# S5 setup: moving the discretised A coefficients to DRAM through TensorE transposes and their copy out of PSUM

A Trainium2 kernel in Tile, reviewed for correctness before it was run.

## The reference

~~~python
import math
import jax, jax.numpy as jnp
from jax import lax
import numpy as np
D_MODEL = 4096
BATCH = 1
SEQ = 256
DEPTH = 2
N_MEM = 256
REC_WIDTH = 3 * D_MODEL // 4
XA_HEADS = 4
XA_HEAD_DIM = D_MODEL // (4 * XA_HEADS)
XA_WIDTH = XA_HEADS * XA_HEAD_DIM
IN_WIDTH = 2 * REC_WIDTH + 2 * XA_WIDTH
MIX_WIDTH = REC_WIDTH + XA_WIDTH
S5_GROUP = 16
S5_GROUPS = REC_WIDTH // S5_GROUP
S5_STATE = 64
S5_DT_MIN = 1e-3
S5_DT_MAX = 1e-1
LRU_BLOCK = 256
LRU_BLOCKS = REC_WIDTH // LRU_BLOCK
LRU_C = 8.0
CONV_W = 4
N_MIXERS = 2
N_A = (DEPTH + 1) // 2
N_B = DEPTH // 2
EPS = 1e-6
kernel_name = 'hybrid_s5_rglru_memxattn_sandwich'
def rmsnorm(x, g):
    xf = x.astype(jnp.float32)
    y = xf * lax.rsqrt(jnp.mean(xf * xf, axis=-1, keepdims=True) + EPS) * g.astype(jnp.float32)
    return y.astype(x.dtype)
def s5_mixer(u, lam_re, lam_im, log_step, b_re, b_im, c_re, c_im, d_skip, w_glu, b_glu):
    bsz, L, _ = u.shape
    f32 = jnp.float32
    uf = u.astype(f32).reshape(bsz, L, S5_GROUPS, S5_GROUP)
    lr = jnp.minimum(lam_re.astype(f32), -1e-4)
    li = lam_im.astype(f32)
    dt = jnp.exp(log_step.astype(f32))[:, None]
    mag = jnp.exp(lr * dt)
    ab_re = mag * jnp.cos(li * dt)
    ab_im = mag * jnp.sin(li * dt)
    den = lr * lr + li * li
    nr = ab_re - 1.0
    ni = ab_im
    coef_re = (nr * lr + ni * li) / den
    coef_im = (ni * lr - nr * li) / den
    br = b_re.astype(f32)
    bi = b_im.astype(f32)
    bb_re = coef_re[..., None] * br - coef_im[..., None] * bi
    bb_im = coef_re[..., None] * bi + coef_im[..., None] * br
    x_re = jnp.einsum('blgc,gpc->lbgp', uf, bb_re)
    x_im = jnp.einsum('blgc,gpc->lbgp', uf, bb_im)
    a_re = jnp.broadcast_to(ab_re, (L,) + ab_re.shape)
    a_im = jnp.broadcast_to(ab_im, (L,) + ab_im.shape)
    def combine(e1, e2):
        a1r, a1i, b1r, b1i = e1
        a2r, a2i, b2r, b2i = e2
        ar = a1r * a2r - a1i * a2i
        ai = a1r * a2i + a1i * a2r
        a2r_b = a2r[:, None]
        a2i_b = a2i[:, None]
        new_br = a2r_b * b1r - a2i_b * b1i + b2r
        new_bi = a2r_b * b1i + a2i_b * b1r + b2i
        return ar, ai, new_br, new_bi
    _, _, s_re, s_im = lax.associative_scan(combine, (a_re, a_im, x_re, x_im), axis=0)
    y = (jnp.einsum('lbgp,gcp->blgc', s_re, c_re.astype(f32))
         - jnp.einsum('lbgp,gcp->blgc', s_im, c_im.astype(f32)))
    y = y.reshape(bsz, L, REC_WIDTH) + d_skip.astype(f32) * uf.reshape(bsz, L, REC_WIDTH)
    g = jax.nn.gelu(y)
    out = g * jax.nn.sigmoid(g @ w_glu.astype(f32) + b_glu.astype(f32))
    return out.astype(u.dtype)
def rglru_mixer(u, conv_w, conv_b, w_a, b_a, w_x, b_x, lam):
    bsz, L, E = u.shape
    f32 = jnp.float32
    xc = lax.conv_general_dilated(
        u, conv_w.reshape(CONV_W, 1, E).astype(u.dtype),
        window_strides=(1,), padding=[(CONV_W - 1, 0)],
        dimension_numbers=('NWC', 'WIO', 'NWC'), feature_group_count=E) + conv_b
    xb = xc.reshape(bsz, L, LRU_BLOCKS, LRU_BLOCK)
    r = jax.nn.sigmoid((jnp.einsum('blhi,hij->blhj', xb, w_a) + b_a).astype(f32)).reshape(bsz, L, E)
    ig = jax.nn.sigmoid((jnp.einsum('blhi,hij->blhj', xb, w_x) + b_x).astype(f32)).reshape(bsz, L, E)
    log_a = -LRU_C * r * jax.nn.softplus(-lam.astype(f32))
    a = jnp.exp(log_a)
    mult = jnp.sqrt(-jnp.expm1(2.0 * log_a))
    mult = jnp.where((jnp.arange(L) == 0)[None, :, None], 1.0, mult)
    bt = mult * (ig * xc.astype(f32))
    def step(h, ab):
        a_t, b_t = ab
        h = a_t * h + b_t
        return h, h
    h0 = jnp.zeros((bsz, E), f32)
    _, hs = lax.scan(step, h0, (jnp.swapaxes(a, 0, 1), jnp.swapaxes(bt, 0, 1)))
    return jnp.swapaxes(hs, 0, 1).astype(u.dtype)
def memory_attention(q, mem_n, w_kv):
    bsz, L, _ = q.shape
    kv = mem_n @ w_kv
    k, v = jnp.split(kv, 2, axis=-1)
    qh = q.reshape(bsz, L, XA_HEADS, XA_HEAD_DIM)
    kh = k.reshape(bsz, N_MEM, XA_HEADS, XA_HEAD_DIM)
    vh = v.reshape(bsz, N_MEM, XA_HEADS, XA_HEAD_DIM)
    s = jnp.einsum('blhd,bnhd->bhln', qh, kh).astype(jnp.float32) * (XA_HEAD_DIM ** -0.5)
    p = jax.nn.softmax(s, axis=-1).astype(vh.dtype)
    o = jnp.einsum('bhln,bnhd->blhd', p, vh)
    return o.reshape(bsz, L, XA_WIDTH)
def setup_inputs(seed: int = 0) -> dict:
    key = jax.random.key(seed)
    ks = iter(jax.random.split(key, 40))
    f32 = jnp.float32
    def nrm(shape, scale):
        return scale * jax.random.normal(next(ks), shape, f32)
    x = nrm((BATCH, SEQ, D_MODEL), 1.0)
    mem = nrm((BATCH, N_MEM, D_MODEL), 1.0)
    w_in = nrm((DEPTH, D_MODEL, IN_WIDTH), D_MODEL ** -0.5)
    w_kv = nrm((DEPTH, D_MODEL, 2 * XA_WIDTH), D_MODEL ** -0.5)
    w_out = nrm((DEPTH, MIX_WIDTH, D_MODEL), MIX_WIDTH ** -0.5)
    pre_norm = 1.0 + nrm((DEPTH, D_MODEL), 0.02)
    post_norm = 1.0 + nrm((DEPTH, D_MODEL), 0.02)
    mem_norm = 1.0 + nrm((DEPTH, D_MODEL), 0.02)
    n_idx = jnp.arange(S5_STATE, dtype=f32)
    s5_lam_re = -0.5 + nrm((N_A, S5_GROUPS, S5_STATE), 0.01)
    s5_lam_im = math.pi * n_idx + nrm((N_A, S5_GROUPS, S5_STATE), 0.01)
    s5_log_step = jax.random.uniform(next(ks), (N_A, S5_GROUPS), f32,
                                     minval=math.log(S5_DT_MIN), maxval=math.log(S5_DT_MAX))
    s5_b_re = nrm((N_A, S5_GROUPS, S5_STATE, S5_GROUP), (2 * S5_GROUP) ** -0.5)
    s5_b_im = nrm((N_A, S5_GROUPS, S5_STATE, S5_GROUP), (2 * S5_GROUP) ** -0.5)
    s5_c_re = nrm((N_A, S5_GROUPS, S5_GROUP, S5_STATE), (2 * S5_STATE) ** -0.5)
    s5_c_im = nrm((N_A, S5_GROUPS, S5_GROUP, S5_STATE), (2 * S5_STATE) ** -0.5)
    s5_d = nrm((N_A, REC_WIDTH), 1.0)
    s5_w_glu = nrm((N_A, REC_WIDTH, REC_WIDTH), REC_WIDTH ** -0.5)
    s5_b_glu = nrm((N_A, REC_WIDTH), 0.01)
    lru_conv_w = nrm((N_B, CONV_W, REC_WIDTH), CONV_W ** -0.5)
    lru_conv_b = nrm((N_B, REC_WIDTH), 0.01)
    lru_w_a = nrm((N_B, LRU_BLOCKS, LRU_BLOCK, LRU_BLOCK), LRU_BLOCK ** -0.5)
    lru_b_a = nrm((N_B, LRU_BLOCKS, LRU_BLOCK), 0.01)
    lru_w_x = nrm((N_B, LRU_BLOCKS, LRU_BLOCK, LRU_BLOCK), LRU_BLOCK ** -0.5)
    lru_b_x = nrm((N_B, LRU_BLOCKS, LRU_BLOCK), 0.01)
    a_pow = jax.random.uniform(next(ks), (N_B, REC_WIDTH), f32, minval=0.9, maxval=0.999)
    a0 = a_pow ** (1.0 / LRU_C)
    lru_lam = jnp.log(a0) - jnp.log1p(-a0)
    return {'x': x, 'mem': mem, 'w_in': w_in, 'w_kv': w_kv, 'w_out': w_out,
            'pre_norm': pre_norm, 'post_norm': post_norm, 'mem_norm': mem_norm,
            's5_lam_re': s5_lam_re, 's5_lam_im': s5_lam_im, 's5_log_step': s5_log_step,
            's5_b_re': s5_b_re, 's5_b_im': s5_b_im, 's5_c_re': s5_c_re, 's5_c_im': s5_c_im,
            's5_d': s5_d, 's5_w_glu': s5_w_glu, 's5_b_glu': s5_b_glu,
            'lru_conv_w': lru_conv_w, 'lru_conv_b': lru_conv_b, 'lru_w_a': lru_w_a, 'lru_b_a': lru_b_a,
            'lru_w_x': lru_w_x, 'lru_b_x': lru_b_x, 'lru_lam': lru_lam}
def reference(x, mem, w_in, w_kv, w_out, pre_norm, post_norm, mem_norm,
              s5_lam_re, s5_lam_im, s5_log_step, s5_b_re, s5_b_im, s5_c_re, s5_c_im,
              s5_d, s5_w_glu, s5_b_glu,
              lru_conv_w, lru_conv_b, lru_w_a, lru_b_a, lru_w_x, lru_b_x, lru_lam):
    h = x
    for i in range(DEPTH):
        hn = rmsnorm(h, pre_norm[i])
        proj = hn @ w_in[i]
        u, gate, q, q_gate = jnp.split(
            proj, [REC_WIDTH, 2 * REC_WIDTH, 2 * REC_WIDTH + XA_WIDTH], axis=-1)
        if i % N_MIXERS == 0:
            j = i // N_MIXERS
            y = s5_mixer(u, s5_lam_re[j], s5_lam_im[j], s5_log_step[j], s5_b_re[j], s5_b_im[j],
                         s5_c_re[j], s5_c_im[j], s5_d[j], s5_w_glu[j], s5_b_glu[j])
        else:
            j = i // N_MIXERS
            y = rglru_mixer(u, lru_conv_w[j], lru_conv_b[j], lru_w_a[j], lru_b_a[j],
                            lru_w_x[j], lru_b_x[j], lru_lam[j])
        m = memory_attention(q, rmsnorm(mem, mem_norm[i]), w_kv[i])
        mixed = jnp.concatenate([y * jax.nn.silu(gate), m * jax.nn.silu(q_gate)], axis=-1)
        out = mixed @ w_out[i]
        h = h + rmsnorm(out, post_norm[i])
    return h
_drawn_inputs = setup_inputs
def setup_inputs(seed=0):
    import zlib
    import numpy as np
    out = dict(_drawn_inputs(seed))
    spreads = {}
    factors = {'post_norm': 2.718,
     'mem_norm': 8.0,
     's5_lam_re': 200.0,
     's5_b_glu': 64.0,
     'lru_b_a': 200.0,
     'lru_b_x': 64.0,
     's5_lam_im': 64.0,
     's5_log_step': 64.0,
     's5_b_re': 64.0,
     's5_b_im': 64.0,
     's5_c_re': 64.0,
     's5_c_im': 64.0,
     'lru_conv_b': 7.975}
    for name, (base, spread) in spreads.items():
        noise = np.random.default_rng([zlib.crc32(name.encode()), seed]).standard_normal(out[name].shape)
        drawn = base * np.exp(spread * noise) if base else spread * noise
        out[name] = __import__('jax').numpy.asarray(drawn.astype(out[name].dtype))
    for name, factor in factors.items():
        out[name] = (out[name] * factor).astype(out[name].dtype)
    return out
~~~

## The kernel before

This version produced NaN or inf:

~~~text
NonfiniteError: psa_1560 has 8192 nan elements, 25%
~~~

Parts that the change does not touch are left out, as marked.

~~~python
from collections import deque
from contextlib import ExitStack
import numpy as np
import concourse.bass as bass
import concourse.tile as tile
from concourse import mybir
from concourse._compat import with_exitstack
from concourse.masks import make_identity
F32 = mybir.dt.float32
F32R = mybir.dt.float32r
I32 = mybir.dt.int32
AF = mybir.ActivationFunctionType
ALU = mybir.AluOpType
PSUM = bass.MemoryType.PSUM
DRAM = bass.MemoryType.DRAM
D = 4096
T = 256
E = 3072
XA = 1024
EPS = 1e-6
KD = D // 128
KE = E // 128
KX = XA // 128
NT = 96
L4 = 4
TQ = T // L4
MAGIC = 12582912.0
SM = {}
# ... lines 29 to 33 left out
SM_W = _o
SHAPE = {"n8": (8, 1), "n2": (2, 4), "n4": (4, 2), "w2": (2, 4), "v": (4, 2)}
def blocks(nm, form=None, n=0):
    return ([(0, n, form)] if form else []) + [(n, nm - n, "w2")]
FORMS = {"u0": [(0, 8, "n8"), (8, 4, "n2"), (12, KE - 12, "w2")], "g0": blocks(KE), "gq0": blocks(KX), "q0": blocks(KX),
# ... lines 39 to 46 left out
class Trunk:
# ... lines 48 to 92 left out
    def act(self, out, a, f=AF.Identity, **kw):
        self.act_t += 0.86 * size(out) + 110
        self.nc.scalar.activation(out=out, in_=a, func=f, **kw)
    def acopy(self, out, a):
        self.act_t += 0.86 * size(out) + 110
        self.nc.scalar.copy(out=out, in_=a)
    def mm(self, out, lhsT, rhs, start, stop, cost):
        self.pe_t += cost
        self.nc.tensor.matmul(out, lhsT=lhsT, rhs=rhs, start=start, stop=stop)
    def dma(self, out, in_):
        out, in_ = (a.bitcast(F32) if a.dtype == F32R else a for a in (out, in_))
# ... lines 104 to 111 left out
    def setup(self):
        tc, ctx = self.tc, self.ctx
        P = lambda name, bufs, **kw: ctx.enter_context(tc.tile_pool(name=name, bufs=bufs, **kw))
# ... lines 115 to 124 left out
        self.pm = self.ps_m.tile([128, 2, T], F32, name="pm")
        self.dram = P("dram", 1, space=DRAM)
        dt = lambda n, s, d=F32: self.dram.tile(s, d, name=n, tag=n)
        self.uF = dt("uF", [KE, 128, T])
        self.aD = dt("aD", [NT, 2, 2, 64])
        self.bD = dt("bD", [3, 128, KE, 2, 64])
        self.gF = dt("gF", [KE, 128, T])
# ... lines 132 to 140 left out
        self.sm = c.tile([128, SM_W], F32, name="sm")
        self.ones = c.tile([128, 128], F32, name="ones")
        self.ident = c.tile([128, 128], F32, name="ident")
        self.n4sp = c.tile([128, KE], F32, name="n4sp")
        self.acc = c.tile([128, 2, T], F32, name="acc")
        self.rbx = c.tile([128, T], F32, name="rbx")
        self.rbm = c.tile([128, T], F32, name="rbm")
        self.colm = c.tile([128, 2], F32, name="colm")
        self.nc.vector.memset(self.ones, 1.0)
        make_identity(self.nc, self.ident)
    def small(self, name, i, n=1):
        o = SM[name][0] + i
        return self.sm[:, o:o + n]
    def acc_square(self, src, first):
        sq = self.stp.tile([128, 2, T], F32, name="sq", tag="sq", bufs=1)
# ... lines 156 to 160 left out
    def rstd(self, rb, col, when, then=None):
# ... lines 162 to 170 left out
        def s1():
            v = self.stp.tile([128, 8], F32, name="nv", tag="nv", bufs=2)
# ... lines 173 to 176 left out
        def s2():
# ... lines 178 to 183 left out
            dg = self.ev.tile([128, T], F32, name="dg", tag="e1")
            st["dg"] = dg
            for n in range(2):
                self.ts(dg[:, n * 128:n * 128 + 128], self.ident, col[:, n:n + 1], ALU.mult)
        def s3():
            ps = self.pm[:, 0, :]
# ... lines 190 to 200 left out
    def prep(self, src, gain, layer, dst, ks, square=False, last=False, rb=None, col=None):
        st = self.stp.tile([128, 2, T], F32, name="st", tag="st")
# ... lines 203 to 242 left out
    def load_w(self, i):
# ... lines 244 to 246 left out
        raw = self.wraw.tile([128, 1024], F32, name="raw", tag="raw")
        self.dma(raw, s["w"][s["idx"]])
        s["raw"] = raw
    def split_w(self, i):
# ... lines 251 to 255 left out
        for h in range(2):
            hi = self.whi.tile([128, 512], F32R, name="hi", tag="hi")
            lo = self.wlo.tile([128, 512], F32R, name="lo", tag="lo")
            s["hi"].append(hi)
            s["lo"].append(lo)
            self.acopy(hi, raw[:, h * 512:h * 512 + 512])
            np_ = 2 if self.fine else 1
            for j in range(np_):
# ... lines 264 to 268 left out
    def mm_step(self, i):
# ... lines 270 to 274 left out
        X = s["operand"]()
        grp, mc, kc, form = s["grp"], s["mc"], s["kc"], s["form"]
        wide = form == "w2"
        if s["kg"] == 0:
            n = 2 if form == "v" else mc if wide else mc // 2
            grp["acc"] = [self.ps_acc.tile([128, 2, T], F32, name="acc", tag="acc") for _ in range(n)]
# ... lines 281 to 314 left out
    def evacuate(self, s, acc):
# ... lines 316 to 319 left out
        elif s["form"] == "w2":
            t = self.ev.tile([128, 2, T], F32, name="e0", tag="e0", bufs=1)
            for m in range(mc):
                self.at(self.step + 1 + (0 if s["whole"] else 2 * m), lambda m=m: self.acopy(t[:, m, :], acc[m][:, 1, :]))
            def add(m):
                self.add(t[:, m, :], t[:, m, :], acc[m][:, 0, :])
# ... lines 326 to 381 left out
    def e(self, tag, dt=F32):
        return self.ev.tile([128, T], dt, name=tag, tag=tag)
# ... lines 384 to 391 left out
    def ev_silu(self, dst):
        def f(m, ps):
            g, sg = self.e("e1"), self.e("e2")
            o = self.ev.tile([128, T], F32, name="e3", tag="e3", bufs=2)
# ... lines 396 to 406 left out
    def ev_v(self, dst, tag="sq"):
        def f(half, n, ps):
            o = self.stp.tile([128, 2, T], F32, name=tag, tag=tag, bufs=1 if tag == "sq" else 2).rearrange("p a b -> p (a b)")
# ... lines 410 to 412 left out
    def put_mixed(self, X, k, y):
        self.acopy(X[:, 0, k, :], y)
        self.at(self.step + 1, lambda: self.sub(X[:, 1, k, :], y, X[:, 0, k, :].bitcast(F32)))
    def ev_glu(self, m, ps):
        st = self.stp.tile([128, 2, T], F32, name="st", tag="st")
# ... lines 418 to 426 left out
    def ev_out(self, layer, m, accs, i, out, last):
        ps = accs[i]
        sq = self.stp.tile([128, 2, T], F32, name="sq", tag="sq", bufs=1)
# ... lines 430 to 453 left out
    def boundary_begin(self):
        self.bdctx = ExitStack()
        self.bd = self.bdctx.enter_context(self.tc.tile_pool(name="bd", bufs=3))
        self.bdl = {}
    def boundary_load(self, c):
        if c >= KD // 2:
            return
        o = self.bd.tile([128, 2, T], F32, name="bo", tag="bo", bufs=2)
        for j in range(2):
            self.dma(o[:, j, :], self.og[2 * c + j])
        self.bdl[c] = o
    def boundary(self):
        self.B = self.big.tile([128, 2, KD, T], F32R, name="Bhn", tag="B")
        rb = self.rbx.unsqueeze(1).to_broadcast([128, 2, T])
        for c in range(KD // 2):
            r = {}
            def f0(c=c, r=r):
                o = self.bdl.pop(c)
                h = self.bd.tile([128, 2, T], F32, name="bh", tag="bh", bufs=4)
                r["h"] = h
                self.mul(h, o, rb)
                self.nc.gpsimd.dma_start(out=h, in_=self.I["x"][2 * c:2 * c + 2].rearrange("k p t -> p k t"),
                                         accum_op=ALU.add)
                self.boundary_load(c + 2)
            def f1(c=c, r=r):
                for j in range(2):
                    k = 2 * c + j
                    self.act(self.B[:, 0, k, :], r["h"][:, j, :], AF.Identity, scale=self.small("pre", KD + k))
                r["sq"] = self.bd.tile([128, 2, T], F32, name="bs", tag="bs", bufs=1)
                self.act(r["sq"], r["h"], AF.Square)
            def f2(c=c, r=r):
                h = r["h"]
                for j in range(2):
                    k = 2 * c + j
                    self.stt(self.B[:, 1, k, :], h[:, j, :], self.small("pre", KD + k),
                             self.B[:, 0, k, :].bitcast(F32), ALU.mult, ALU.subtract)
                if c == 0:
                    self.vcopy(self.acc, r["sq"])
                else:
                    self.add(self.acc, self.acc, r["sq"])
                for j in range(2):
                    self.dma(self.h1[2 * c + j], h[:, j, :])
                if c == KD // 2 - 1:
                    self.rstd(self.rbx2, self.colm2, self.step + 1, then=self.set_rb)
            w = self.step + 1 + 5 * c // 2
            self.at(w, f0)
            self.at(w + 2, f1)
            self.at(w + 3, f2)
    def set_rb(self):
        self.rbx = self.rbx2
        self.bdctx.close()
        self.lru_begin()
    def ev_g1(self, m, ps):
        st = self.stp.tile([128, 2, T], F32, name="st", tag="st")
        self.dma(st[:, 0, :], self.hs[m])
        g, sg = self.e("e1"), self.e("e2")
        self.mul(g, ps, self.rbx)
        self.act(sg, g, AF.Sigmoid)
        def b():
            self.mul(g, g, sg)
            self.mul(g, g, st[:, 0, :])
            self.put_mixed(self.A, m, g)
        self.at(self.step + 1, b)
    def ev_out1(self, m, accs, i):
        if m == 0:
            self.fin = self.big.tile([128, 2, KD, T], F32, name="Bfin", tag="B")
        def out(k, ps, g):
            self.act(self.fin[:, 0, k, :], ps, AF.Identity, scale=g)
            self.dma(self.fin[:, 1, k, :], self.h1[k])
        self.ev_out(1, m, accs, i, out, lambda: self.rstd(None, self.colm2, self.step, then=self.final))
    def final(self):
        k0 = 0
        for c, n in enumerate((4, 4, 4, 4, 4, 4, 4, 2, 2)):
            k = slice(k0, k0 + n)
            k0 += n
            rb = self.pm[:, 0, :].unsqueeze(1).to_broadcast([128, n, T])
            o, h = self.fin[:, 0, k, :], self.fin[:, 1, k, :]
            self.mul(o, o, rb)
            if c in (0, 2, 3, 5):
                self.nc.gpsimd.tensor_tensor(out=o, in0=o, in1=h, op=ALU.add)
            else:
                self.add(o, o, h)
            q = self.nc.scalar if c % 2 else self.nc.sync
            q.dma_start(out=self.out[k].rearrange("k p t -> p k t"), in_=o)
    def poly(self, p, x, cs):
        self.ts(p, x, cs[0], ALU.mult, cs[1], ALU.add)
        for i, c in enumerate(cs[2:]):
            self.mul(p, p, x)
            self.fill()
            self.ts(p, p, c, ALU.add)
            self.fill()
            if i % 2:
                yield
    def exp_gen(self, y, x, t):
        k, r, p, z, ki = t
        self.ts(y, x, -104.0, ALU.max, 88.0, ALU.min)
        self.ts(k, y, 1.4426950408889634, ALU.mult, MAGIC, ALU.add)
        self.ts(k, k, MAGIC, ALU.subtract)
        yield
        self.stt(r, k, -0.693359375, y, ALU.mult, ALU.add)
        self.stt(r, k, 2.12194440e-4, r, ALU.mult, ALU.add)
        self.mul(z, r, r)
        yield
        yield from self.poly(p, r, [1.9875691500e-4, 1.3981999507e-3, 8.3334519073e-3, 4.1665795894e-2,
                         1.6666665459e-1, 5.0000001201e-1])
        yield
        self.mul(p, p, z)
        self.add(p, p, r)
        self.ts(p, p, 1.0, ALU.add)
        self.ts(k, k, -126.0, ALU.max, 127.0, ALU.add)
        self.ts(k, k, 8388608.0, ALU.mult)
        self.vcopy(ki, k)
        yield
        self.ts(z, y, -87.33, ALU.is_ge)
        self.mul(p, p, z)
        self.mul(y, p, ki.bitcast(F32))
        yield
    def sincos_gen(self, s, c, th, t):
        k, r, z, q, m1, m2 = t
        self.ts(k, th, 0.6366197723675814, ALU.mult, MAGIC, ALU.add)
        self.ts(k, k, MAGIC, ALU.subtract)
        yield
        self.stt(r, k, -1.5703125, th, ALU.mult, ALU.add)
        self.stt(r, k, -4.837512969970703125e-4, r, ALU.mult, ALU.add)
        self.stt(r, k, -7.54978995489188216e-8, r, ALU.mult, ALU.add)
        self.mul(z, r, r)
        yield
        self.ts(q, k, 0.25, ALU.mult, 0.375, ALU.subtract)
        self.ts(s, z, -1.9515295891e-4, ALU.mult, 8.3321608736e-3, ALU.add)
        self.ts(c, z, 2.443315711809948e-5, ALU.mult, -1.388731625493765e-3, ALU.add)
        self.ts(q, q, MAGIC, ALU.add)
        self.mul(s, s, z)
        self.mul(c, c, z)
        yield
        self.ts(q, q, MAGIC, ALU.subtract)
        self.ts(s, s, -1.6666654611e-1, ALU.add)
        self.ts(c, c, 4.166664568298827e-2, ALU.add)
        self.stt(q, q, -4.0, k, ALU.mult, ALU.add)
        self.mul(s, s, z)
        self.mul(c, c, z)
        yield
        self.ts(m1, q, 0.5, ALU.mult, 0.25, ALU.subtract)
        self.mul(s, s, r)
        self.mul(c, c, z)
        self.ts(m1, m1, MAGIC, ALU.add)
        self.add(s, s, r)
        self.stt(c, z, -0.5, c, ALU.mult, ALU.add)
        yield
        self.ts(m1, m1, MAGIC, ALU.subtract)
        self.ts(c, c, 1.0, ALU.add)
        self.stt(m1, m1, -2.0, q, ALU.mult, ALU.add)
        self.ts(m2, m1, -1.0, ALU.mult, 1.0, ALU.add)
        yield
        self.mul(k, s, m2)
        self.mul(z, c, m1)
        self.mul(r, c, m2)
        self.add(k, k, z)
        self.mul(z, s, m1)
        self.ts(m2, q, 2.5, ALU.is_ge)
        self.add(r, r, z)
        yield
        self.ts(m1, q, 1.5, ALU.is_ge)
        self.ts(z, q, 0.5, ALU.is_ge)
        self.ts(m1, m1, -2.0, ALU.mult, 1.0, ALU.add)
        self.sub(z, z, m2)
        self.mul(s, k, m1)
        self.ts(z, z, -2.0, ALU.mult, 1.0, ALU.add)
        self.mul(c, r, z)
        yield
    def s5(self):
        I, at = self.I, self.at
        es = ExitStack()
        sp = es.enter_context(self.tc.tile_pool(name="s5", bufs=2))
        X0 = self.big.tile([128, 16384], F32, name="Bs5", tag="B")
        XN = NT * 2 * (TQ + 1)
        X = X0[:, 0:XN].rearrange("p (n c t) -> p n c t", n=NT, c=2)
        tail = lambda o, n: X0[:, XN + o:XN + o + n]
        cf = sp.tile([128, 10 * NT], F32, name="cf", bufs=1)
        col = lambda i: cf[:, i * NT:(i + 1) * NT]
        ar, ai = col(0), col(1)
        kc = [(col(2 + 2 * i), col(3 + 2 * i)) for i in range(L4)]
        kr, nki = kc[0]
        aux = sp.tile([128, 768], F32, name="aux", bufs=1)
        A4 = aux[:, 0:4 * NT].rearrange("p (n a b) -> p n a b", a=2, b=2)
        m = aux[:, 4 * NT:8 * NT].rearrange("p (n a b) -> p n a b", a=2, b=2)
        sc = [X0[:, i * NT:(i + 1) * NT] for i in range(20)]
        lr, li, dt, th, den, nr, t0, t1 = sc[0:8]
        tmp = sc[8:15]
        ki = sc[15].bitcast(I32)
        self.dma(X0[:, 0:2 * NT].rearrange("p (c n) -> p c n", c=2), I["s5l"][:, 0:2, :])
        self.dma(th, I["s5l"][:, 2, :])
        yield "wait"
        yield "wait"
        self.ts(lr, lr, -1e-4, ALU.min)
        yield from self.exp_gen(dt, th, tmp[0:4] + [ki])
        self.mul(th, li, dt)
        self.mul(t0, lr, dt)
        yield from self.exp_gen(t1, t0, tmp[0:4] + [ki])
        yield from self.sincos_gen(ai, ar, th, tmp[0:6])
        self.mul(ai, ai, t1)
        self.mul(ar, ar, t1)
        asb = X0[:, 2048:2304].rearrange("p (k q) -> p k q", k=2)
        ps = self.ps_x.tile([128, 2, T], F32, name="psa", tag="x")
        for k in range(2):
            self.pe_t += 214
            self.nc.tensor.transpose(ps[:, k, 0:128], cf[:, 128 * k:128 * k + 128], self.ident)
        self.ts(nr, ar, -1.0, ALU.add)
        yield
        self.acopy(asb, ps[:, :, 0:128])
        self.mul(den, lr, lr)
        self.mul(t0, li, li)
        self.add(den, den, t0)
        self.recip(den, den)
        yield
        for k, n, rows in ((0, 0, asb[0:NT, 0]), (1, 0, asb[NT:128, 0]), (1, 128 - NT, asb[0:2 * NT - 128, 1])):
            self.dma(self.aD[n:n + rows.shape[0], :, k], rows.rearrange("n (g q) -> n g q", g=2))
        self.mul(t0, nr, lr)
        self.mul(t1, ai, li)
        self.add(t0, t0, t1)
        self.mul(kr, t0, den)
        yield
        self.mul(t0, ai, lr)
        self.mul(t1, nr, li)
        self.sub(t0, t1, t0)
        self.mul(nki, t0, den)
        yield
        for (pr, pi), (qr, qi) in zip(kc, kc[1:]):
            self.mul(t0, pr, ar)
            self.mul(t1, pi, ai)
            self.add(qr, t0, t1)
            self.mul(t0, pi, ar)
            self.mul(t1, pr, ai)
            self.sub(qi, t0, t1)
            yield
        self.mul(t0, ar, ar)
        self.mul(t1, ai, ai)
        self.sub(nr, t0, t1)
        self.mul(t0, ar, ai)
        self.ts(den, t0, 2.0, ALU.mult)
        yield
        self.mul(t0, nr, nr)
        self.mul(t1, den, den)
        self.sub(A4[:, :, 0, 0], t0, t1)
        self.sub(A4[:, :, 1, 1], t0, t1)
        yield
        self.mul(t0, nr, den)
        self.ts(A4[:, :, 0, 1], t0, 2.0, ALU.mult)
        self.ts(A4[:, :, 1, 0], t0, -2.0, ALU.mult)
        W = [sp.tile([128, 1024], F32, name="W0", bufs=1), tail(0, 1024), tail(1024, 1024)]
        for t in W:
            self.nc.gpsimd.memset(t, 0.0)
        yield
        for h in range(2):
            for f in self.s5_a_b(X0[:, 4096:], h * KE // 2, KE // 2):
                yield f() if f else "wait"
        for _ in range(3):
            yield "wait"
        self.nc.gpsimd.memset(X[:, :, :, 0:1], 0.0)
        st = {}
        wv = [w.rearrange("p (i k q) -> p i k q", i=4, k=2) for w in W]
        us = [tail(2048 + 256 * i, 256) for i in range(4)]
        def x_load(ct, w, u):
            u = u.rearrange("p (i t) -> p i t", i=4)
            src = self.uF[ct].rearrange("(i c) (e t) -> e c i t", i=4, e=L4)
            for e in range(L4):
                b = I["s5bc"] if e == L4 - 1 else self.bD[e]
                bv = b.rearrange("(i g c) t k q -> t g k c i q", i=4, g=2)
                for g in range(2):
                    r = slice(32 * e + 16 * g, 32 * e + 16 * g + 16)
                    for k in range(2):
                        self.dma(w[r, :, k, 64 * g:64 * g + 64], bv[ct, g, k])
                self.dma(u[32 * e:32 * e + 32], src[e])
            st["x", ct] = (w, u, self.step)
        def x_mm(ct):
            w, u, _ = st.pop(("x", ct))
            ps = self.ps_x.tile([128, 4, 2, TQ], F32, name="psx", tag="x")
            for i in range(4):
                for k in range(2):
                    self.mm(ps[:, i, k, :], w[:, i, k, :], u[:, i, :], True, True, 224)
            self.acopy(X[:, 4 * ct:4 * ct + 4, :, 1:], ps)
        v4 = lambda t, j=4: t.rearrange("p (c j m) -> p c j m", c=2, j=j)
        Cb = [W[0], sp.tile([128, 1024], F32, name="C1", bufs=1)]
        Cs = [c.rearrange("p (s k j m) -> p s k j m", s=L4, k=2, j=4) for c in Cb]
        D = [aux[:, 384 * i:384 * i + 384].rearrange("p (s m) -> p s m", s=3) for i in range(2)]
        def y_load(ct, part):
            s = st.setdefault(ct, {})
            if part == 0:
                s["craw"] = v4(tail(1536 + 128 * (ct % 2), 128))
                self.dma(s["craw"], I["s5c"][ct])
            elif part == 1:
                s["b2"] = v4(tail(1792 + 256 * (ct % 2), 256))
                self.dma(s["b2"], I["s5b2"][ct])
            else:
                s["u"] = sp.tile([128, T], F32, name="u", tag="u")
                self.dma(s["u"], self.uF[ct])
        def y_coef(ct):
            s = st[ct]
            P, Q = v4(tail(2304, 128)), v4(tail(2432, 128))
            g = self.nc.gpsimd
            for i, (re, im) in enumerate(kc):
                C = Cs[ct % 2][:, i]
                b = lambda v: v[:, 4 * ct:4 * ct + 4].unsqueeze(1).unsqueeze(3).to_broadcast([128, 2, 4, 16])
                g.tensor_tensor(out=P, in0=s["craw"], in1=b(re), op=ALU.mult)
                g.tensor_tensor(out=Q, in0=s["craw"], in1=b(im), op=ALU.mult)
                for h in range(2):
                    r, c = slice(64 * h, 64 * h + 64), slice(16 * h, 16 * h + 16)
                    g.tensor_tensor(out=C[r, 0, :, c], in0=P[r, 0], in1=Q[r, 1], op=ALU.add)
                    g.tensor_tensor(out=C[r, 1, :, c], in0=Q[r, 0], in1=P[r, 1], op=ALU.subtract)
        def d_mm(ct):
            s = st[ct]
            s["d"] = self.ps_x.tile([128, 3, 32], F32, name="psd", tag="x")
            for k in range(2):
                for j in range(4):
                    self.mm(s["d"][32 * j:32 * j + 32], s["b2"][:, k, j, :], Cs[ct % 2][:, 0:3, k, j, :],
                            k == 0, k == 1, 66)
        def d_copy(ct):
            d = D[ct % 2]
            for j in range(4):
                r = slice(32 * j, 32 * j + 32)
                self.acopy(d[r, :, r], st[ct]["d"][r])
        def y_mm(ct):
            s = st[ct]
            ps = self.pm[:, 1, :].rearrange("p (e t) -> p e t", e=L4)
            s["y"] = ps
            C, d, u = Cs[ct % 2], D[ct % 2], s["u"].rearrange("p (e t) -> p e t", e=L4)
            for i in range(3):
                self.mm(ps[:, i:3, :], d[:, i, :], u[:, 0:3 - i, :], i == 0, False, 330 - 53 * i)
            for e in range(L4):
                o = e == L4 - 1
                for k in range(2):
                    for j in range(4):
                        self.mm(ps[32 * j:32 * j + 32, e, :], C[:, 0 if o else e + 1, k, j, :],
                                X[:, ct * 4 + j, k, o:o + TQ], o and k == 0, e > 1 and k == 1, 60)
        def y_tasks(ct, S):
            s = st.setdefault(ct, {})
            y = tail(256 * (ct % 4), 256)
            w = tail(1024 + 256 * (ct % 2), 256)
            def f3():
                self.stt(y.rearrange("p (t e) -> p e t", e=L4), s["u"].rearrange("p (e t) -> p e t", e=L4),
                         self.small("d", ct), s["y"], ALU.mult, ALU.add)
            def f4():
                self.act(w, y, AF.Square)
                self.act(w, w, AF.Identity, scale=0.044715, bias=self.ones[:, 0:1])
            def f8():
                self.dma(self.gF[ct], y)
                self.done.add(("g", ct))
                del st[ct]
            at(S - 6, lambda: y_load(ct, 0))
            at(S - 5, lambda: y_load(ct, 1))
            at(S - 4, lambda: y_coef(ct))
            at(S, lambda: y_load(ct, 2))
            at(S, lambda: d_mm(ct))
            at(S + 1, lambda: d_copy(ct))
            at(S + 2, lambda: y_mm(ct))
            at(S + 3, f3)
            at(S + 4, f4)
            at(S + 5, lambda: self.mul(w, w, y))
            at(S + 6, lambda: self.act(w, w, AF.Sigmoid, scale=1.5957691216057308))
            at(S + 7, lambda: self.mul(y, y, w))
            at(S + 8, f8)
        a = z = 0
        while z < KE:
            if a < KE and a < z + 3 and ("u", a) in self.done:
                x_load(a, wv[a % 3], us[a % 4])
                a += 1
            if a > z and st["x", z][2] <= self.step - 3:
                x_mm(z)
                z += 1
            yield "wait"
        for c in Cb:
            self.nc.gpsimd.memset(c, 0.0)
        self.pen = 20
        for t in range(1, TQ):
            sb = X[:, :, :, t:t + 1].to_broadcast([128, NT, 2, 2])
            self.mul(m, A4, sb)
            self.seqfill()
            xt = X[:, :, :, t + 1]
            self.add(xt, xt, m[:, :, 0, :])
            self.seqfill()
            self.add(xt, xt, m[:, :, 1, :])
            self.seqfill()
            yield
        self.pen = 120
        self.nc.gpsimd.memset(aux, 0.0)
        S = self.step + 7
        for ct in range(KE):
            y_tasks(ct, S + 3 * ct)
        while ("g", KE - 1) not in self.done:
            yield "wait"
        es.close()
    def s5_a_b(self, region, t0, n):
        tt = slice(t0, t0 + n)
        A, B, P, Q = (region[:, 128 * n * i:128 * n * i + 128 * n].rearrange("p (t k q) -> p t k q", k=2, q=64)
                      for i in range(4))
        a5 = self.aD.rearrange("(t j) g k q -> j g t (k q)", j=4)
        half = [slice(0, n // 2), slice(n // 2, n)]
        bc = lambda k, h: A[:, h, k].unsqueeze(2).to_broadcast([128, n // 2, 2, 64])
        def load():
            self.dma(B, self.I["s5bc"][:, tt])
            for j in range(4):
                for g in range(2):
                    r = slice(32 * j + 16 * g, 32 * j + 16 * g + 16)
                    self.dma(A[r].rearrange("p t k q -> p t (k q)"),
                             a5[j, g, tt].unsqueeze(0).to_broadcast([16, n, 128]))
        work = [load, None, None, None]
        for i, (x, y) in enumerate(((B, P), (P, B), (B, P))):
            def add(h, y=y):
                self.sub(y[:, h, 0], y[:, h, 0], Q[:, h, 1])
                self.fill()
# ... lines 863 to 873 left out
    def attention(self, layer, X):
        es = ExitStack()
        ap = es.enter_context(self.tc.tile_pool(name=f"att{layer}", bufs=2))
        L = {}
        def load(h):
            if h >= 4:
                return
            q = ap.tile([128, 2, T], F32, name="q", tag="q")
            k = ap.tile([128, 2, T], F32, name="k", tag="k")
            v = ap.tile([128, 2, T], F32, name="v", tag="v")
            s = ap.tile([128, 2, T], F32, name="s", tag="s")
# ... lines 885 to 893 left out
        for h in range(4):
            load(h + 1)
            q, k, v, s = L.pop(h)
            ps = self.ps_x.tile([128, 2, T], F32, name="pss", tag="x")
# ... lines 898 to 901 left out
            p = ap.tile([128, 2, T], F32, name="p", tag="p", bufs=1)
            sc = ap.tile([128, 8], F32, name="sc", tag="sc")
# ... lines 904 to 919 left out
            pst = self.ps_x.tile([128, 2, T], F32, name="pst", tag="x")
            for n in range(2):
                for l in range(2):
                    self.pe_t += 214
                    self.nc.tensor.transpose(pst[:, n, l * 128:l * 128 + 128], p[:, l, n * 128:n * 128 + 128],
                                             self.ident)
            yield "wait"
            self.acopy(pT, pst)
            yield "wait"
            yield "wait"
            pso = self.ps_x.tile([128, 2, T], F32, name="pso", tag="x")
# ... lines 931 to 935 left out
            o = X()[:, :, KE + 2 * h:KE + 2 * h + 2, :]
            self.acopy(o[:, 0], s)
            yield "wait"
            self.sub(o[:, 1], s, o[:, 0].bitcast(F32))
# ... lines 940 to 942 left out
    def lru_setup(self):
        lam = self.small("lam", 0, KE)
        lp = self.lp
        s = [lp.tile([128, KE], F32, name=f"ls{i}", tag=f"ls{i}", bufs=1) for i in range(6)]
        ki = lp.tile([128, KE], I32, name="lki", tag="lki", bufs=1)
# ... lines 948 to 965 left out
    def lru_begin(self):
        self.lpctx = ExitStack()
        self.lp = self.lpctx.enter_context(self.tc.tile_pool(name="lru", bufs=2))
        self.side.append(self.lru_setup())
    def lru_block(self, b, G):
        lp, at = self.lp, self.at
        L = self.lru[b] = {}
        cw = lambda t, m: self.small("cw", t * KE + m)
        def load():
            L["u"] = lp.tile([128, 2, T], F32, name="u", tag="u", bufs=1)
            for j in range(2):
                self.dma(L["u"][:, j], self.uF[2 * b + j])
        def c0():
            L["xc"] = lp.tile([128, 2, T], F32, name="xc", tag="xc")
# ... lines 980 to 987 left out
        def c2():
            L["xhl"] = lp.tile([128, 2, 2, T], F32R, name="xhl", tag="xhl", bufs=1)
            self.acopy(L["xhl"][:, 0], L["xc"])
        def c3():
            self.sub(L["xhl"][:, 1], L["xc"], L["xhl"][:, 0].bitcast(F32))
        def g0(m):
            i = 2 * b + m
            if m == 0:
                L["r"] = lp.tile([128, 2, T], F32, name="r", tag="r", bufs=1)
                L["ig"] = lp.tile([128, 2, T], F32, name="ig", tag="ig", bufs=1)
# ... lines 998 to 1001 left out
        def g1():
            L["q"] = lp.tile([128, 2, T], F32, name="q", tag="q", bufs=1)
# ... lines 1004 to 1011 left out
        def g4():
            L["a"] = lp.tile([128, 2, T], F32, name="a", tag="a", bufs=1)
# ... lines 1014 to 1034 left out
    def gate_step(self, s):
        L = self.lru[s["idx"]]
        hi, lo = s["hi"], s["lo"]
        ps = [self.ps_x.tile([128, 2, T], F32, name="psg", tag="x") for _ in range(2)]
# ... lines 1039 to 1052 left out
    def build(self):
# ... lines 1054 to 1056 left out
        self.colm2 = c.tile([128, 2], F32, name="colm2")
        self.rbx2 = c.tile([128, T], F32, name="rbx2")
        self.dma(self.sm, I["small"])
        self.act(self.colm2, self.ones[:, 0:2])
        self.A = self.big.tile([128, 2, KD, T], F32R, name="A", tag="A")
        A, B = (lambda: self.A), (lambda: self.B)
# ... lines 1063 to 1105 left out
        def g_turn(nl=0, ns=0):
            if nl < KE // 2 and nl < ns + 2 and ("g", 2 * nl + 1) in self.done:
                st = self.stp.tile([128, 2, T], F32, name="st", tag="st")
# ... lines 1109 to 1111 left out
            if gl and gl[0][1] <= self.step - 2:
                st, _ = gl.popleft()
                k = slice(2 * ns, 2 * ns + 2)
                self.acopy(self.A[:, 0, k, :], st)
                self.sub(self.A[:, 1, k, :], st, self.A[:, 0, k, :].bitcast(F32))
                self.done.add(("gload", 2 * ns + 1))
# ... lines 1118 to 1121 left out
        def start_B():
            self.B = self.big.tile([128, 2, KD, T], F32R, name="Bmix", tag="B")
# ... lines 1124 to 1146 left out
def lay(w, mc=4, kc=2):
    K, M = w.shape
# ... lines 1149 to 1152 left out
def layout(i):
    A = {k: np.asarray(v) for k, v in i.items()}
# ... lines 1155 to 1157 left out
    W = {"glu": A["s5_w_glu"][0]}
# ... lines 1159 to 1173 left out
    r["small"] = np.concatenate([parts[n] for n in SM], axis=1)
    pl = lambda v: v.reshape(NT, 128).T
    ls = np.repeat(A["s5_log_step"][0][:, None], 64, axis=1)
    r["s5l"] = np.ascontiguousarray(np.stack([pl(A["s5_lam_re"][0]), pl(A["s5_lam_im"][0]), pl(ls)], axis=1))
# ... lines 1178 to 1191 left out
def build_nc(arrays):
    import concourse.bacc as _bacc
    nc = _bacc.Bacc("TRN2", target_bir_lowering=False, num_devices=1)
    I = {}
    for name, a in arrays.items():
        I[name] = nc.dram_tensor(f"in_{name}", a.shape, mybir.dt.from_np(a.dtype), kind="ExternalInput").ap()
    out = nc.dram_tensor("out_0", (KD, 128, T), F32, kind="ExternalOutput").ap()
# ... lines 1199 to 1209 left out
~~~

## The change

The S5 setup keeps the real and imaginary parts of A as 2·96 adjacent columns of `cf` and needs them with the tile index on partitions, so that `aD` can be written with contiguous rows. The change transposes exactly those 192 columns: one full block of 128 and one block of 64. The copy from PSUM to SBUF is split the same way. The columns of `cf` beyond 192, which hold coefficients computed later, are no longer touched.

~~~diff
--- before.py
+++ after.py
@@ -653,14 +653,15 @@
         self.mul(ai, ai, t1)
         self.mul(ar, ar, t1)
         asb = X0[:, 2048:2304].rearrange("p (k q) -> p k q", k=2)
         ps = self.ps_x.tile([128, 2, T], F32, name="psa", tag="x")
-        for k in range(2):
+        for k, n in ((0, 128), (1, 2 * NT - 128)):
             self.pe_t += 214
-            self.nc.tensor.transpose(ps[:, k, 0:128], cf[:, 128 * k:128 * k + 128], self.ident)
+            self.nc.tensor.transpose(ps[0:n, k, 0:128], cf[:, 128 * k:128 * k + n], self.ident)
         self.ts(nr, ar, -1.0, ALU.add)
         yield
-        self.acopy(asb, ps[:, :, 0:128])
+        self.acopy(asb[:, 0], ps[:, 0, 0:128])
+        self.acopy(asb[0:2 * NT - 128, 1], ps[0:2 * NT - 128, 1, 0:128])
         self.mul(den, lr, lr)
         self.mul(t0, li, li)
         self.add(den, den, t0)
         self.recip(den, den)
~~~

## The check

The check is the build for the chip, then a run in the instruction-level simulator with its race detector on. The run must end, and the outputs must be finite and agree with the reference within bounds. The ways it can end:

A. it passes
B. a data race: two accesses to the same memory (SBUF, PSUM or DRAM) that nothing orders, a PSUM bank conflict among them
C. a semaphore race: a wait that different increments can meet, or an increment or clear that is not ordered with a wait and can change what the wait sees
D. deadlock or hang: instructions wait on each other for ever, whether the build finds the cycle, the simulator stops, or the run times out
E. NaN or inf turns up in an output or on the way
F. wrong values: finite, but they differ from the reference by more than the check allows
G. a read of memory that was never written or still holds another tile's data, or an access out of bounds
H. the build refuses the kernel: no space, an operand or instruction that the hardware rules do not allow, or a check of the builder such as low-precision accumulation
I. the chip stops the program with an error

## The review, before the run

**The reported NaN.** `cf` holds `ar` in columns 0:96, `ai` in 96:192, and `kr`, `nki` and the other `kc` pairs from 192 on. At the transposes only columns 0:192 have been written. The old second transpose read 128:256, so 64 unwritten columns became 64 PSUM rows of 128 values. That is 8192 of the 32768 elements read, exactly the reported 25%, so the rest of that read was finite.

**New transposes.** `n` is 128, then `2 * NT - 128` = 64. The second reads `cf[:, 128:192]`, shape [128, 64], against the 128×128 identity and writes `ps[0:64, 1, 0:128]`. Contraction is over 128 partitions and the output is [64, 128], so the shapes agree. Both outputs lie in one bank. The Trainium skill's page on PSUM says a starting write clears written bits and not data, so block 0 survives the second transpose. The attention code packs four transposes into one bank the same way.

**Copies.** `asb[:, 0]` takes 128×128 and `asb[0:64, 1]` takes 64×128. No unwritten part of `ps` is read. `asb` is X0 columns 2048:2304. The twenty `sc` slices end at 1920, and the `s5_a_b` region spans 4096 to 10240, so there is no overlap.

**DMAs to `aD`.** The rows are `asb[0:96, 0]` to k=0, `asb[96:128, 0]` to k=1 n 0:32, and `asb[0:64, 1]` to k=1 n 32:96. Every element of `aD` is written and no unwritten row of `asb` is read. Partition p is g·64+q from `pl`, so `"n (g q) -> n g q"` matches the later view `"(t j) g k q -> j g t (k q)"`. Ordering between `aD` writes and loads follows from the DRAM tile's tracked accesses.

**Downstream reads of X0.**
- `X` takes 12480 columns and `tail` has 3904. The x phase ends at tail offset 3072 and the y phase at 2560.
- `X[:, :, :, 0:1]` is memset and columns 1: are filled for 24·4 = 96 tiles. The scan reads t = 1..63 and writes up to column 64.
- Two `W` buffers and four `us` slots rotate inside tracked tiles. The off-diagonal part of each `w` comes from the memset.
- `aux` is zeroed after the scan, before `d_copy` fills the diagonal blocks of `D`.

**PSUM groups in `y_mm`.** The `i == 0` matmul starts e = 0..2 on all quadrants. The remaining terms accumulate and each quadrant stops at e=2, k=1. Only then does e=3 start, so the cleared bits harm no open sum. `pm[:, 1, :]` shares that bank with the `pm[:, 0, :]` of `rstd`, but it is the same tile and same-bank accesses are kept in program order. `d_mm` gives each j its own quadrant.

**Numerics.** `s5_log_step` is scaled by 64, giving about −442 to −147. `exp_gen` clamps to −104, then its `is_ge` mask makes dt exactly 0. The reference also underflows to 0. Hence A = 1+0i and every `kc` is 0. X is a finite running sum and the S5 output reduces to `d * u`. Neither precision in this transpose nor the A-power path can move the result unless something becomes non-finite. `den` is safe because lam_re is near −100.

**Build and pacing.** Tiles, tags and slot counts are unchanged. One extra ScalarE copy adds about 110 to `act_t`, which could shift filler work slightly. Tracked dependencies should absorb that.

**Least trusted place.** The elided end of `s5_a_b` and the stages that depend on the new `aD` path come after the point where the earlier run stopped. The split fp32r projections, attention and LRU stages are also only partly visible. A second fault could still appear there. The visible parts close each suspicion.

Chances: A 0.74, B 0.04, C 0.01, D 0.03, E 0.05, F 0.06, G 0.03, H 0.03, I 0.01.

Forecast: A

## The result

The version passed the check. It also gave the right result on a Trainium2 chip.

## Why

**What the earlier run decides.** The version before stopped with `psa_1560 has 8192 nan elements, 25%`. The old copy `self.acopy(asb, ps[:, :, 0:128])` read 128·2·128 = 32768 elements, and 8192 is 64 rows of 128. At that point only columns 0:192 of `cf` had been written, `ar` in 0:96 and `ai` in 96:192. The old second transpose took columns 128:256, so 64 of its columns were unwritten. A transpose turns each such column into one output row, which gives exactly the reported count.

**Those rows were dead values.** The DMAs take `asb[0:NT, 0]`, `asb[NT:128, 0]` and `asb[0:2 * NT - 128, 1]`, that is 96 + 32 + 64 = 192 rows. No NaN row was on its way to `aD`. The run stopped because the copy read non-finite elements.

**Why the new transposes hold.** The loop `for k, n in ((0, 128), (1, 2 * NT - 128))` makes the second transpose read columns 128:192 and write `ps[0:64, 1, 0:128]`. The contraction is still over 128 partitions, so the full `self.ident` still fits. Cutting the identity to 64 rows as well would have broken the match between the operands.

**Why the copies had to change too.** After narrowing, `ps[64:128, 1, 0:128]` is never written by these transposes. Leaving the single whole copy in place would have read PSUM that nothing in this tile wrote. The new second copy stops at row `2 * NT - 128`, the same bound as the transpose and the third DMA. That slip was not run.

**Two transposes in one bank.** `psa` is 2·256 fp32, or 2 KiB per partition, which is one bank. The second transpose may clear written bits in the quadrants it touches, but nothing accumulates onto block 0 afterwards. Its data stays readable, as the Trainium skill's page on PSUM describes for packed transposes.

**Ordering.** The ScalarE copies read `ps` after TensorE writes it, and the DMAs read `asb` after the copies. `s5_a_b` then reads `self.aD`. All are tile accesses that the framework tracks, and no line orders them by hand. The `yield` steps set when the code is issued and add no ordering between these accesses. `asb` occupies X0 columns 2048:2304, above the `sc` slices that end at 1920 and below the region from 4096. The later writes of `X` over those columns go to the same tracked tile `X0`.

**Numerics.** `s5_log_step` times 64 lies near −442 to −147. `exp_gen` clamps at −104 and its mask `self.ts(z, y, -87.33, ALU.is_ge)` makes dt exactly 0. The magnitude is then 1, sine is 0 and cosine is 1, so A is 1+0i and every pair in `kc` is 0. The reference underflows to the same values.

**What the evidence does not settle.** Because every `kc` is 0, the state sum is multiplied by zero and the S5 output before the gelu reduces to `d * u`. A finite but wrong order of rows in `aD` would be hidden by these inputs. The index views agree on paper, with `pl` and `"n (g q) -> n g q"` giving the same g and q. The pass does not test them. The lines left out are covered only by the pass itself.

## On a chip

A simulator pass shows that no read of unwritten memory surfaced as an error, but by itself it leaves open what PSUM holds on silicon once the second transpose has cleared bits in the shared bank. The skill's PSUM page supports that only bits are cleared, and the reported chip run gave the right result. With these inputs neither run tests the values in `aD` beyond their being finite; those rest on the code.

## The review in hindsight

The forecast was right. The deciding step was "64 unwritten columns became 64 PSUM rows of 128 values. That is 8192 of the 32768 elements read". It ties the whole reported count to one cause and shows the rest of that read was finite. The review then checked that the copies and the DMA row ranges use the same bound of 64, which closes the matching slip on the PSUM side.

It also worked out that A is 1+0i and every `kc` is 0. It used this to say that the path cannot move the result unless something becomes non-finite, but did not spell out that the check is therefore blind to a wrong layout of `aD`.

One statement is inaccurate: "Two `W` buffers and four `us` slots rotate". `W` has three buffers, one in the pool and two in `tail`, used as `wv[a % 3]` under `a < z + 3`. The conclusion stands, because the matmul for tile a − 3 is already issued when buffer a % 3 is loaded again.

## What to carry to other kernels

When a simulator reports a NaN count, divide it by the row length and match it to the columns that no earlier line has written; an exact match points to a likely source. When a transpose or matmul is narrowed in its output rows, carry the same bound to the PSUM output slice, the copy out and every later reader. A value that no result depends on can still stop the run if an instruction reads it before it is written. Check also whether the test inputs multiply the changed path by zero, because then a pass says little about its values.
